# A change to a kernel

A Trainium2 kernel in raw Bass. Each change is traced through the code before it is run; then its result is given, and at the end why.

## The inputs

From the reference program:

~~~python
D_MODEL = 1024
BATCH = 1
SEQ = 512
DEPTH = 2
N_MIXERS = 2
N_A_LAYERS = (DEPTH + 1) // 2
N_B_LAYERS = DEPTH // 2
DIL_CONFIGS = ((128, 1), (512, 4), (2048, 16))
N_GROUPS = len(DIL_CONFIGS)
A_HEADS = 8
A_HEAD_DIM = 128
A_WIDTH = A_HEADS * A_HEAD_DIM
A_QKV_COLS = 3 * N_GROUPS * A_WIDTH
B_HEADS = 8
Q_LORA = 256
KV_LORA = 128
NOPE_DIM = 128
ROPE_DIM = 64
V_DIM = 128
QK_DIM = NOPE_DIM + ROPE_DIM
B_IN_COLS = Q_LORA + KV_LORA + ROPE_DIM
D_FF = 4 * D_MODEL
ROPE_THETA = 10000.0
EPS = 1e-6
Q_BLOCK = 128
NEG_FILL = -1e30
POOL_WINDOWS = (2, 4, 8, 16)
N_POOL_GROUPS = 4
POOL_GROUP_DIM = D_MODEL // 16
POOL_WIDTH = N_POOL_GROUPS * POOL_GROUP_DIM
HEAD_DIM = 64
N_Q_HEADS = D_MODEL // 128
N_KV_HEADS = 2
GROUP = N_Q_HEADS // N_KV_HEADS
Q_WIDTH = N_Q_HEADS * HEAD_DIM
KV_WIDTH = N_KV_HEADS * HEAD_DIM
WINDOW = 128
ROT_DIM = HEAD_DIM // 4
ROPE_THETA_2 = 500000.0
CONV_WIDTH = D_MODEL // 4
CONV_K = 3
N_BRANCHES = 3
FFN_K = 3
ALPHA = (2 * DEPTH) ** 0.25
def setup_inputs(seed=0):
    out = dict(first_inputs(seed))
    for name, value in second_inputs(seed + 1).items():
        if name != "x":
            out[name + "_2"] = value
    return out
def setup_inputs(seed=0):
    import zlib
    import numpy as np
    out = dict(_drawn_inputs(seed))
    spreads = {}
    factors = {'a_q_gain': 6.308,
     'a_k_gain': 5.762,
     'b_q_a_gain': 8.0,
     'b_kv_a_gain': 2.864,
     'b_q_gain': 8.0,
     'b_k_gain': 8.0,
     'pool_scale_2': 2.824,
     'attn_sinks_2': 59.568}
    for name, (base, spread) in spreads.items():
        noise = np.random.default_rng([zlib.crc32(name.encode()), seed]).standard_normal(out[name].shape)
        drawn = base * np.exp(spread * noise) if base else spread * noise
        out[name] = __import__('jax').numpy.asarray(drawn.astype(out[name].dtype))
    for name, factor in factors.items():
        out[name] = (out[name] * factor).astype(out[name].dtype)
    return out
~~~

## The kernel

This version passes the check below. Parts that the changes do not touch are left out, as marked.

~~~python
from contextlib import ExitStack, contextmanager
import numpy as np
import concourse.bass as bass
from concourse import mybir
F32 = mybir.dt.float32
F32R = mybir.dt.float32r
BF16 = mybir.dt.bfloat16
I32 = mybir.dt.int32
ALU = mybir.AluOpType
ACT = mybir.ActivationFunctionType
AX_X = mybir.AxisListType.X
P = 128
S = 512
# ... lines 14 to 30 left out
H_SCALE = 64.0 ** -0.5
# ... lines 32 to 34 left out
C_IDENT, C_ONES, C_MEAN, C_HALF, C_SWAP = (P * n for n in range(5))
# ... lines 36 to 42 left out
L_POOL, L_CONV, L_LN1G, L_LN1B, L_LN2G, L_LN2B, L_SINK = 0, 2, 8, 16, 24, 32, 40
# ... lines 44 to 46 left out
N_LALL = N_LPAR + 2 * P
# ... lines 48 to 53 left out
    for pair in range(1, M_STEPS // M_PER):
        if j == m_round_at(pair) + lag:
            return pair
H_PARTS = ((0, 3), (3, 2), (5, 2), (7, 4))
H_TWIST = {3: 2, 5: 2, 7: 2}
H_STEPS = 16
H_PAIRS = H_STEPS // 2
# ... lines 61 to 67 stand in the diff
H_LAYER = dict(slab=120, group=32 + 2 * len(H_PARTS) + H_SUMS + len(H_GATES) + 1, split=4 + 8 + 8 + 2 * UP_SETS + 8, att=16, hl=1, sq=16, ln=2, ts=2,
               up=UP_SETS - H_SUMS, tw=2 * H_SUMS)
def paired(first):
    return first in H_TWIST and first != H_PARTS[-1][0]
class Pos:
    def __init__(self, n, terms=()):
        self.n, self.terms = n, tuple(terms)
# ... lines 75 to 78 left out
    def times(self, k):
        return Pos(self.n * k, [(per * k, i) for per, i in self.terms])
    def value(self, k=0):
        v = self.n + k
        for per, i in self.terms:
            v = i * per + v
        return v
# ... lines 86 to 91 left out
class Counts:
    NAMES = ("slab", "group", "split", "sq", "qk", "att", "ts", "hl", "ln", "up", "pre", "tw")
    def __init__(self):
        self.at = {name: Pos(0) for name in self.NAMES}
    def take(self, name, k=1):
        at = self.at[name]
        self.at[name] = at + k
        return at
    @contextmanager
    def stage(self, **adds):
        start = dict(self.at)
        yield
        for name in self.NAMES:
            went = self.at[name].n - start[name].n
            assert went in (0, adds.get(name, 0)), (name, went, adds)
            self.at[name] = start[name] + adds.get(name, 0)
    @contextmanager
    def loop(self, eng, runs, adds):
        start = dict(self.at)
        with eng.Fori(0, runs) as i:
            for name in self.NAMES:
                self.at[name] = start[name].inside(adds.get(name, 0), i)
            with self.stage(**adds):
                yield i
        for name in self.NAMES:
            self.at[name] = start[name] + runs * adds.get(name, 0)
# ... lines 118 to 120 left out
            yield i
def staggered(steps, lags, *pieces):
    for j in range(steps + max(lags)):
        for lag, piece in zip(lags, pieces):
# ... lines 125 to 131 stand in the diff
def block_program(nc, n_slabs, x_in, weights, consts, tables, masks_a, swaps_a, gains, table_h, layer_in, posn, out):
    with ExitStack() as ctx:
        def sb(name, shape, dt=F32):
            return ctx.enter_context(nc.sbuf_tensor(name, shape, dt))
        def sem(name):
            return ctx.enter_context(nc.semaphore(name))
# ... lines 138 to 140 left out
        MH = sb("MH", [P, KT, S], F32R)
        ML = sb("ML", [P, KT, S], F32R)
# ... lines 143 to 147 left out
        lpar = sb("lpar", [P, N_LALL])
# ... lines 149 to 155 left out
        def tiles(at, n=1):
            return arena[:, at * S:(at + n) * S]
        def tiles3(at, n):
            return tiles(at, n).rearrange("p (n s) -> p n s", s=S)
        ident, ones = cst[:, C_IDENT:C_IDENT + P], cst[:, C_ONES:C_ONES + P]
# ... lines 161 to 170 left out
        sq_hi, sq_lo = MH[:, 6:8, :], ML[:, 6:8, :]
        rs = tiles3(11, 4)
        rsn = tiles(13)
        sq_first = tiles3(18, 8)
        sq_late = (tiles(8), tiles(9), tiles(10), tiles(14))
        xg, t1, t2 = tiles(15), tiles(16), tiles(17)
        hf = tiles3(15, NHF)
        rs_first = tiles(36)
        warm = tiles(36)
        relu = tiles3(18, 2)
        prob = tuple(tiles(18 + n) for n in range(6)) + tuple(
# ... lines 182 to 209 left out
        x_sum = [tiles(at, 2).rearrange("p (n t) -> p n t", n=4) for at in (40, 5, 7, 9)]
        t_raw = tiles(13, 4).rearrange("p (m j c) -> p m j c", m=4, j=2)
        t_hi, t_lo = (tuple(tiles_r(at + 8 * n, 4).rearrange("p (m j c) -> p m j c", m=4, j=2)
                            for n in range(2)) for at in (18, 22))
        tw_ffn, tw_up = (tiles(at, 3).rearrange("p (n t) -> p n t", t=256) for at in (40, 9))
        tw_out, up_out = tiles3(40, 2), tiles3(9, 2)
        hf2 = tiles3(11, 2)
        cosH, sinH = tiles(0), tiles(1)
        invc = tiles3(2, 2)
        mask_h = arena[:, 4 * S:4 * S + 256]
        posf = tiles(22)
# ... lines 221 to 232 left out
        up_y, up_silu, up_hf = tiles3(5, 2), tiles(7), tiles(8)
        up_raw = [tiles(at, 2).rearrange("p (n t) -> p n t", t=S) for at in (26, 28, 30, 32)]
        rest = arena_r[:, 12 * S:18 * S].rearrange("p (n t) -> p n t", t=S)[:, 0:6:5, :]
        up_sums = [(MH[:, 6:8, :], ML[:, 6:8, :])] + [
            tuple(tiles_r(at, 2).rearrange("p (n t) -> p n t", t=S) for at in pair) for pair in ((34, 36), (38, 40))] + [
            (tiles_r(42, 2).rearrange("p (n t) -> p n t", t=S), rest)]
        XT4 = XT[:, :, :].rearrange("p (n k) s -> p n k s", k=2)
        gx_raw = [tiles(at, 2).rearrange("p (n t) -> p n t", t=256) for at in (24, 26, 28, 30)]
        gx = [(HH[:, 0:KT:2, 256:S], HL[:, 0:KT:2, 256:S])] + [
            tuple(tiles_r(at, 2).rearrange("p (n t) -> p n t", t=256) for at in pair)
            for pair in ((32, 34), (36, 38), (40, 42))]
        g_raw = [tiles(at, 2).rearrange("p (m c) -> p m c", c=256) for at in (20, 22)]
        g_hi, g_lo = ([tiles_r(at, 2).rearrange("p (m c) -> p m c", c=256) for at in pair] for pair in ((28, 24), (30, 26)))
        c_raw = [tiles(at, 2).rearrange("p (m c) -> p m c", c=256) for at in (5, 7)]
        c_hi, c_lo = ([tiles_r(at, 2).rearrange("p (m c) -> p m c", c=256) for at in pair] for pair in ((36, 42), (38, 13)))
        gy_raw = [tiles(at, 2).rearrange("p (n t) -> p n t", t=256) for at in (13, 18, 20, 22)]
        gy = [tuple(x[:, 2 * m:2 * m + 2, :].rearrange("p a (b t) -> p (a b) t", t=256) for x in (MH, ML)) for m in range(4)]
        tw_conv = [tiles(at, 3).rearrange("p (n t) -> p n t", t=256) for at in (18, 20)]
        tw_gate, gate_out = tiles(13, 3).rearrange("p (n t) -> p n t", t=256), tiles3(13, 2)
        CP = 2 + S
        cx = arena[:, 24 * S:24 * S + 2 * CP].rearrange("p (n s) -> p n s", s=CP)
        qh = tiles3(27, 5)
# ... lines 255 to 262 stand in the diff
        t1H, t2H = tiles(40), tiles(41)
        turn1, turn2 = tiles3(9, 2), tiles3(40, 2)
        ps = ctx.enter_context(nc.psum_tensor("ps", [P, 8, S], F32))
        psf = ps[:, :, :].rearrange("p b s -> p (b s)")
# ... lines 267 to 282 left out
        att_s, att_m, att_e, att_n = sem("att_s"), sem("att_m"), sem("att_e"), sem("att_n")
# ... lines 284 to 286 left out
        att_t, att_c, att_o, att_h = sem("att_t"), sem("att_c"), sem("att_o"), sem("att_h")
        lat_taken = sem("lat_taken")
        mp_gained, mp_copied, mp_rope = sem("mp_gained"), sem("mp_copied"), sem("mp_rope")
        mp_turned, kr_gained, kr_turned = sem("mp_turned"), sem("kr_gained"), sem("kr_turned")
        lat_sq, lat_sum, lat_rs = sem("lat_sq"), sem("lat_sum"), sem("lat_rs")
        mp_proj, mp_sq, mp_added, mp_sum = sem("mp_proj"), sem("mp_sq"), sem("mp_added"), sem("mp_sum")
        mp_rs, mp_done, mp_v, mp_free, mp_low = sem("mp_rs"), sem("mp_done"), sem("mp_v"), sem("mp_free"), sem("mp_low")
# ... lines 294 to 300 stand in the diff
        gt_sum, gt_gate = sem("gt_sum"), sem("gt_gate")
        gy_sum, gy_hi, gy_done = sem("gy_sum"), sem("gy_hi"), sem("gy_done")
        gx_sum, gx_hi, gx_done = sem("gx_sum"), sem("gx_hi"), sem("gx_done")
        vt_ready, vt_turned = sem("vt_ready"), sem("vt_turned")
# ... lines 305 to 330 left out
        def h_width(n):
            return P if n == 0 else 2 * P
        def h_steps(pair):
            return [(s, 2 * (pair % 2) + s) for s in range(2)]
        def h_stat(pair, kind):
            at = 20 * (pair % 2) + 4 * H_STATS.index(kind)
            return col[:, at:at + 4]
        def h_turned(g, at, n):
            base = h_bank(g, 6) * S + at
            return psf[:, base:base + n]
        def h_out(g):
            base = h_bank(g, 7) * S
            return psf[:, base:base + 2 * P]
# ... lines 344 to 377 left out
        def wait_set_free(eng, g):
            eng.wait_ge(acc_free[g.mod(2)], g.div(2).times(FREE).value(FREE))
        def wait_taken(eng, g, parts=FREE):
            eng.wait_ge(acc_free[g.mod(2)], g.div(2).times(FREE).value(FREE + parts))
        def wait_used(eng, slab):
            eng.wait_ge(w_used, slab.value(1 + SLOTS))
# ... lines 384 to 427 left out
        def _(act):
# ... lines 429 to 432 left out
            def high_part(s, w=SLAB):
                n = s.mod(SLOTS)
                act.wait_ge(w_load[n], s.div(SLOTS).times(16).value(16))
# ... lines 436 to 458 left out
            def write_high(dst, src, s):
                act.wait_ge(split_src, s.value(1))
                act_f(dst, src, ACT.Copy).then_inc(split_hi, 1)
            def first_norm(gain):
# ... lines 463 to 471 left out
                def first_high(slab):
                    act.wait_ge(w_load[slab], 16)
                    act.wait_ge(w_used, slab + 1)
                    act_f(wh[:, slab, :], raw[:, slab, :], ACT.Copy).then_inc(w_hi, 1)
# ... lines 476 to 496 left out
                act_f(ones_r[:, :], ones, ACT.Copy).then_inc(ones_ready, 1)
# ... lines 498 to 554 left out
            def a_copies(g, tset, first):
                for t in (first, first + 1):
                    act_f(qk[:, 4 * tset + t, :], bank(g, t), ACT.Copy).then_inc(qk_kept, 1)
# ... lines 558 to 575 left out
            def a_next(g, n, q):
                here, s = c.take("group"), c.take("slab", 4)
# ... lines 578 to 592 left out
            def a_turned(pair, g, unit):
                act.wait_ge(ap_t, 8 * pair + unit + 1)
                act_f(pT[:, unit % 2, :], bank(g, unit % 2), ACT.Copy).then_inc(ap_c, 1)
            def a_high(pair, g, hd):
                act.wait_ge(ap_o, 2 * pair + hd + 1)
                act_f(MH[:, 2 * pair + hd, :], a_out(g, hd), ACT.Copy).then_inc(ap_h, 1)
            def a_finish(pair, g):
                here, s = c.take("group"), c.take("slab", 4)
# ... lines 601 to 613 left out
            def a_pair(pair, before, second):
# ... lines 615 to 626 left out
                act_f(vA[:, :, :], ps[:, 4 * g.mod(2):4 * g.mod(2) + 4, :], ACT.Copy).then_inc(acc_free[g.mod(2)], FREE)
# ... lines 628 to 636 left out
                act_f(vB[0:64, 1:5, :], src[64:P], ACT.Copy).then_inc(ap_v, 1)
                high_parts(s + (SLOTS + 1), 1)
                return g
            def twist_high(k):
                act.wait_ge(raw_taken, raw_read(TWIST_UNITS[k]))
                act_f(t_hi[k % 2], t_raw, ACT.Copy).then_inc(tw_hi, 1)
            def twist_copy(k, g, tw):
                act.wait_ge(tw_first, k + 1)
                act_f(tw[:, 5], tw_bank(g, 0)[:, 0], ACT.Copy).then_inc(tw_copied, 1)
            def twist_square(k, i, sp):
# ... lines 647 to 651 left out
                act_f(MH[:, 2 * i:2 * i + 2, :], tw_out, ACT.Square).then_inc(split_hi, 2)
            def scaled_highs(last_up, layer):
# ... lines 654 to 656 left out
                act_f(HH[:, 1:KT:2, 256:S], XS[:, 1:KT:2, 256:S], ACT.Copy).then_inc(xs_hi, 1)
            def sum_high(n, layer):
# ... lines 659 to 663 left out
                act_f(dst, x_sum[n], ACT.Copy).then_inc(xs_hi, 1)
            def ffn(between, layer):
                s0, k0 = c.at["slab"], c.take("tw", 12).n
                def first_quarter():
                    for half in range(2):
                        g, last = set_of(4, *((enter_scale, 3) if half == 0 else ()))
                        s = c.take("split", 4)
                        for t in range(4):
# ... lines 672 to 677 left out
                            act_f(MH[:, 4 * half + t, :], relu[:, t % 2, :], ACT.Square).then_inc(split_hi, 1)
# ... lines 679 to 714 left out
            before = None
            for pair in range(A_HEADS // 2):
                with c.stage(**A_PAIR):
                    before = a_pair(pair, before, second)
# ... lines 719 to 755 left out
            def m_key_high(b, pair, h):
                act_f(k_hi[pair % 2][h], ps[:, b, :], ACT.Copy).then_inc(mn_hi, 1)
# ... lines 758 to 835 left out
            def m_copy(j):
                act.wait_ge(att_t, (a + j).value(1))
                act_f(pTM[:, j % 2, :], ps[:, 2, :], ACT.Copy).then_inc(att_c, 1)
            def m_exp(j):
                act.wait_ge(att_m, (a + j).value(1))
                act_f(smM[j % 3], smM[j % 3], ACT.Exp, scale=q_scale(j), bias=col[:, 2 + j % 2:3 + j % 2],
                      accum_out=col[:, 4 + j % 2:5 + j % 2]).then_inc(att_e, 1)
            def m_high(j):
                act.wait_ge(att_o, (a + j).value(1))
                act_f(MH[:, j // 4, (j % 4) * P:(j % 4 + 1) * P], m_out(j), ACT.Copy).then_inc(att_h, 1)
# ... lines 846 to 861 left out
            def copy_high(s, first, g):
                for t in range(4):
                    wait_taken(act, g, t + 1)
                    act_f(HH[:, first + t, :], XT[:, first + t, :], ACT.Copy).then_inc(split_hi, 1)
# ... lines 866 to 872 left out
            def closing(nslab, beta, end=False):
# ... lines 874 to 898 left out
                if end:
                    act_f(t2H, bank(gl, 1), ACT.Copy, scale=-1.0).then_inc(off_ready, 1)
                for k, at in enumerate(HALVES):
                    act.wait_ge(ln_var, ln.times(2).value(k + 1))
# ... lines 903 to 925 left out
            def up_sum_highs(n):
                for m in range(4):
                    act.wait_ge(up_sum, n + m + 1)
                    act_f(up_sums[m][0], up_raw[m], ACT.Copy).then_inc(up_hi, 1)
            def gate_high(u):
# ... lines 931 to 934 left out
                act_f(t_hi_u, t_raw_u, ACT.Copy).then_inc(gt_hi, 1)
            def gate_sum_high(layer, m):
                act.wait_ge(gx_sum, 4 * layer + m + 1)
                act_f(gx[m][0], gx_raw[m], ACT.Copy).then_inc(gx_hi, 1)
            def set_slab():
                high_parts(c.take("slab") + SLOTS, 1)
            def gate_twisted(k, before):
                g, s, u = c.take("group", 2), c.take("slab", 4), 2 * k
                for i in range(2):
# ... lines 944 to 947 left out
                    act_f(tw_gate[:, 5], tw_bank(g + i, 0)[:, 0], ACT.Copy).then_inc(gt_copied, 1)
# ... lines 949 to 951 left out
                    if i == 0:
                        wait_taken(act, before)
# ... lines 954 to 1037 left out
            for layer in turns(c, DEPTH2, H_LAYER):
                hl = c.take("hl")
                g, last = set_of(4, done=2 if layer else 0)
                act.wait_ge(h_ready, hl.value(1))
                act.dma_start(lpar[:, :], layer_in[layer]).then_inc(layer_load, 16)
                wait_used(act, last)
                for dst, t in ((u[:, 0, 16:UP], 0), (u[:, 1, 16:UP], 1), (xc[:, 0, :], 2), (xc[:, 1, :], 3)):
                    act_f(dst, bank(g, t), ACT.Copy).then_inc(acc_free[g.mod(2)], 1)
                for m in range(4):
                    act.wait_ge(gy_sum, 4 * layer + m + 1)
                    act_f(gy[m][0], gy_raw[m], ACT.Copy).then_inc(gy_hi, 1)
                g, last = set_of(2)
                wait_used(act, last)
                act_f(qh[:, 4, :], bank(g, 0), ACT.Copy).then_inc(acc_free[g.mod(2)], 1)
                act_f(vtH, bank(g, 1), ACT.Copy).then_inc(vt_ready, 1)
                gkv = g
                def values_out():
                    act.wait_ge(vt_turned, hl.value(1))
                    vps = bank(gkv, 2).rearrange("p (t s) -> p t s", s=P)
                    act_f(vzH[:, 0, :, 0:64], vps[:, :, 0:64], ACT.Copy).then_inc(acc_free[gkv.mod(2)], 1)
                    act_f(vzH[:, 1, :, 64:P], vps[:, :, 64:P], ACT.Copy).then_inc(acc_free[gkv.mod(2)], 2)
# ... lines 1059 to 1065 left out
                for t in range(4):
                    act_f(qh[:, t, :], bank(g, t), ACT.Copy).then_inc(acc_free[g.mod(2)], 1)
                high_parts(s + 7, 1)
                g, s = c.take("group", 2), c.take("slab", 4)
                for i in range(2):
# ... lines 1071 to 1074 left out
                    act_f(tw_conv[i][:, 5], tw_bank(g + i, 0)[:, 0], ACT.Copy).then_inc(gt_copied, 1)
# ... lines 1076 to 1078 left out
                gate, s = c.take("group"), c.take("slab", 4)
                g = c.take("group")
                act.wait_ge(layer_load, hl.times(16).value(16))
                for t in range(2):
                    act.wait_ge(mix_done, hl.times(2).value(t + 1))
                    act_f(pooled[:, t, :], bank(g, t), ACT.Identity, scale=lpar[:, L_POOL + t:L_POOL + t + 1])\
# ... lines 1085 to 1087 left out
                for t in range(2):
                    act_f(MH[:, t, :], pooled[:, t, :], ACT.Copy).then_inc(split_hi, 1)
                log_and_exp()
                def gate_slab(n, low, half):
                    n, at = (s + (SLOTS + n)).mod(SLOTS), slice(512 * half, 512 * half + 512)
                    if not low:
                        act_f(wh[:, n, at], raw[:, n, at], ACT.Copy)
# ... lines 1095 to 1098 left out
                a = c.take("att", H_STEPS)
                def exps(pair, s, n):
                    if s == 0:
                        act.wait_ge(att_m, (a + 2 * pair).value(2))
                        act_f(h_stat(pair, "sink"), h_stat(pair, "gap"), ACT.Exp)
# ... lines 1104 to 1110 stand in the diff
                def turned(j):
                    w = 2 * P if j % 4 == 0 else 4 * P
                    act.wait_ge(att_t, (a + j).value(1))
                    act_f(pTH[:, j % 2, 0:w], h_turned(gate, 0, w), ACT.Copy).then_inc(att_c, 1)
# ... lines 1115 to 1153 stand in the diff
                    act_f(sg[:, t, :], sg[:, t, :], ACT.Sigmoid).then_inc(gate_ready, 1)
                merged = c.at["split"]
                for half in range(2):
                    for b, k in enumerate((1, 2, 1)):
                        if half or b:
                            before = c.at["group"] + (-1)
                            if (half, b) in H_GATES:
                                gate_twisted(10 * layer + 2 + 2 * H_GATES.index((half, b)), before)
                            else:
# ... lines 1163 to 1167 left out
                                wait_taken(act, before)
# ... lines 1169 to 1189 left out
        def _(pe):
            c = Counts()
            mm = nc.tensor.matmul
            def wait_low(s):
                slot, turns = s.mod(SLOTS), s.div(SLOTS)
                if slot >= FIRST_LOW:
                    pe.wait_ge(w_lo[slot], turns.times(16).value(16))
                elif turns.terms or turns.n:
                    pe.wait_ge(w_lo[slot], turns.times(16).value(0))
# ... lines 1199 to 1217 left out
            def features(nslab, xh, xl, ready, first=0, n_tiles=4, width=512, per_slab=2, between=None, at=1, inside=None,
                         high_ready=None, each_bank=False):
                n_k = nslab * per_slab
                def body(g, slot, k, kt):
# ... lines 1222 to 1247 left out
                    for t in range(n_tiles):
                        if each_bank and kt == 0:
                            pe.wait_ge(acc_free[g.mod(2)], g.div(2).times(FREE).value(t + 1))
# ... lines 1251 to 1456 left out
            before = None
            for pair in range(A_HEADS // 2):
                with c.stage(**A_PAIR):
                    if pair:
                        before = a_pair(pair, nothing, nothing, None, before)
                    else:
                        before = a_pair(pair, split_ready(s1), split_ready(s2), first_norm, before)
            def heads_ready(kt):
                if kt >= 6:
                    wait_taken(pe, before, 2 * (kt - 5))
# ... lines 1467 to 1559 left out
            def m_transpose(j):
                if j > 0:
                    pe.wait_ge(att_c, (a + j).value(0))
                pe.wait_ge(att_n, (a + j).value(1))
# ... lines 1564 to 1566 left out
            def m_output(j):
# ... lines 1568 to 1570 left out
                pe.wait_ge(att_c, (a + j).value(1))
# ... lines 1572 to 1616 left out
            def closing(nslab, xh, xl, end=False):
# ... lines 1618 to 1656 left out
                for k, b in enumerate((2, 0)):
                    pe.wait_ge(ln_sum, ln.times(2).value(k + 1))
                    mm(bank(gl, b)[:, HALVES[k]], mean_w, sq8[KT - 1][:, HALVES[k]], start=True, stop=True)\
                        .then_inc(ln_ms, 1)
                if end:
# ... lines 1662 to 1665 left out
                    for dst in kept:
                        mm(dst, ident, t2H, start=False, stop=True).then_inc(centred, 1)
# ... lines 1668 to 1715 left out
            for layer in turns(c, DEPTH2, H_LAYER):
                hl = c.take("hl")
# ... lines 1718 to 1720 left out
                def turn_values(g):
                    pe.wait_ge(vt_ready, hl.value(1))
                    for t in range(4):
                        op = nc.tensor.transpose(bank(g, 2)[:, t * P:(t + 1) * P], vtH[:, t * P:(t + 1) * P], ident)
# ... lines 1725 to 1730 left out
                gate, s = c.take("group"), c.take("slab", 4)
                a = c.take("att", H_STEPS)
                def gate_tiles(first, n):
                    for i in range(first, first + n):
# ... lines 1735 to 1738 left out
                        for w, x in ((wh, HH), (wh, HL), (wl, HH)):
                            op = mm(bank(gate, t), w[:, slot, at:at + P], x[:, kt, :],
                                    start=(kt == 0 and w is wh and x is HH), stop=(kt == KT - 1 and w is wl))
# ... lines 1742 to 1744 left out
                def mix():
                    g = c.take("group")
                    wait_set_free(pe, g)
                    pe.wait_ge(layer_load, hl.times(16).value(16))
                    for t in range(2):
                        pe.wait_ge(pool_ready, hl.times(2).value(t + 1))
                        mm(bank(g, t), lpar[:, L_MIX + t * P:L_MIX + (t + 1) * P], pooled[:, t, :], start=True, stop=True)\
                            .then_inc(mix_done, 1)
                def scores(pair):
                    t = pair // 2
                    if pair == 0:
                        pe.wait_ge(qh_done, hl.times(5).value(5))
                        pe.wait_ge(mix_taken, hl.times(2).value(2))
                    else:
                        pe.wait_ge(att_m, (a + 2 * pair).value(0))
                    for s, n in h_steps(pair):
                        keys = slice(max(n - 1, 0) * P, (n + 1) * P)
                        for h in range(2):
                            rows = slice(64 * h, 64 * h + 64)
                            op = mm(h_scores(gate, s, h, h_width(n)), qh[rows, t, n * P:(n + 1) * P], kH[rows, keys],
                                    start=True, stop=True)
                    op.then_inc(att_s, 2)
                def transpose(j):
                    if j > 0:
# ... lines 1769 to 1781 stand in the diff
                                at, cols = (h * per + k) * P, slice(64 * h, 64 * h + 64)
                                op = mm(h_out(gate)[cols, s * P:(s + 1) * P], vzH[:, h, n - per + 1 + k, cols],
                                        pTH[:, s, at:at + P], start=(k == 0), stop=(k == per - 1))
                    op.then_inc(att_o, 2)
                wait_set_free(pe, gate)
# ... lines 1787 to 1804 stand in the diff
                branches = ((1, 0, split_ready(s4)), (2, 2, nothing), (1, 6, split_ready(s4 + 2)))
                for half in range(2):
                    for b, (k, at, ready) in enumerate(branches):
                        if (half, b) in H_GATES:
# ... lines 1809 to 1815 left out
                        features(k, MH, ML, ready, first=at, each_bank=not half and not b)
# ... lines 1817 to 1822 left out
                closing(sets, MH, ML, layer == DEPTH2 - 1)
        @block.vector
        def _(dve):
# ... lines 1826 to 2049 left out
            def twist_raw(k, s):
                n = s.mod(SLOTS)
                for m in range(2):
                    dve.wait_ge(w_load[n + m], s.div(SLOTS).times(16).value(16))
# ... lines 2054 to 2065 left out
            def gate_raw(u, s):
                n, (t, _, _) = s.mod(SLOTS), unit(u)
                dve.wait_ge(w_load[n], s.div(SLOTS).times(16).value(16))
# ... lines 2069 to 2127 left out
            def twist_hidden(i, sp):
                dve.wait_ge(split_hi, sp.value(2 * i + 2))
                at = slice(2 * i, 2 * i + 2)
                v.tensor_tensor(ML[:, at, :], hf2, MH[:, at, :], ALU.subtract).then_inc(split_done, 2)
# ... lines 2132 to 2157 left out
            def ffn(after_first, layer):
# ... lines 2159 to 2171 left out
                def first_quarter():
                    for half in range(2):
# ... lines 2174 to 2180 left out
                        for t in range(5):
# ... lines 2182 to 2189 left out
                            if t >= 1:
                                dve.wait_ge(split_hi, (s + t).value(0))
                                v.tensor_tensor(ML[:, 4 * half + t - 1, :], hf[:, (t - 1) % NHF, :],
                                                MH[:, 4 * half + t - 1, :], ALU.subtract).then_inc(split_done, 1)
# ... lines 2194 to 2235 left out
            def normed(t, tile):
                dve.wait_ge(lat_rs, 1 + t // 2)
                return v.scalar_tensor_tensor(out=tile, in0=lat[:, t, :], scalar=par[:, gains3[t]:gains3[t] + 1],
                                              in1=rs[:, t // 2, :], op0=ALU.mult, op1=ALU.mult)
# ... lines 2240 to 2338 left out
            def m_top(j):
# ... lines 2340 to 2349 left out
                v.tensor_scalar(col[:, 2 + j % 2:3 + j % 2], col[:, j % 2:j % 2 + 1], q_scale(j), -1.0, ALU.mult, ALU.mult)\
                    .then_inc(att_m, 1)
            m_bottom = normalise_row(S, smM)
            def m_normalise(j):
                dve.wait_ge(att_e, (a + j).value(1))
                m_bottom(j).then_inc(att_n, 1)
            def m_low(j):
                dve.wait_ge(att_h, (a + j).value(1))
                at = slice((j % 4) * P, (j % 4 + 1) * P)
                v.tensor_tensor(ML[:, j // 4, at], m_out(j), MH[:, j // 4, at], ALU.subtract).then_inc(mp_low, 1)
# ... lines 2360 to 2400 left out
            def closing(nslab, scale, gamma, beta, end=False):
# ... lines 2402 to 2426 left out
                for t in range(4, KT):
                    if t == KT - 1:
                        break
                    dve.wait_ge(ln_tile, ln.times(3).value(t - 3))
# ... lines 2431 to 2461 left out
                def variance(k, b):
                    at = HALVES[k]
                    dve.wait_ge(ln_ms, ln.times(2).value(k + 1))
# ... lines 2465 to 2508 left out
            def up_twisted(first, sets, more):
                k, s, sp = c.take("tw", 2 * sets).n, c.at["slab"], c.take("split", 2 * sets)
                def low_part(i):
                    dve.wait_ge(split_hi, (sp + i).value(1))
                    v.tensor_tensor(ML[:, i, :], up_hf, MH[:, i, :], ALU.subtract).then_inc(split_done, 1)
# ... lines 2514 to 2549 left out
            def up_part(first, sets):
# ... lines 2551 to 2563 left out
                for k in range(n_twist, sets):
# ... lines 2565 to 2570 left out
                    for w in (1, 0):
                        for t in range(4):
                            if w:
                                dve.wait_ge(y_ready, n.times(4).value(t + 1))
# ... lines 2575 to 2580 left out
                    def make(t, tile):
                        dve.wait_ge(silu_ready, n.times(2).value(t + 1))
# ... lines 2583 to 2592 left out
            for layer in turns(c, DEPTH2, H_LAYER):
                hl, hl_slab = c.take("hl"), c.at["slab"]
# ... lines 2595 to 2617 left out
                def turned(tiles, taken):
                    n = len(tiles)
                    x = qh[:, tiles[0]:tiles[0] + n, :]
                    cos, sin = (table.unsqueeze(1).broadcast_to((P, n, S)) for table in (cosH, sinH))
                    wait_taken(dve, *taken)
                    v.stream_shuffle(turn2[:, 0:n, :], x, HALF_TURN)
                    v.tensor_tensor(turn1[:, 0:n, :], x, cos, ALU.mult)
                    dve.drain()
                    v.tensor_tensor(turn2[:, 0:n, :], turn2[:, 0:n, :], sin, ALU.mult)
                    dve.drain()
# ... lines 2628 to 2631 left out
                def rope_queries(t, n):
                    turned(range(t, t + n), (gq, t + n))
# ... lines 2634 to 2652 left out
                gate, _ = skip_set(4)
                c.take("group")
                wait_taken(dve, g0)
                dve.wait_ge(layer_load, hl.times(16).value(16))
# ... lines 2657 to 2659 left out
                for w in (2, 1, 0):
                    for t in range(2):
                        tap = lpar[:, L_CONV + 2 * w + t:L_CONV + 2 * w + t + 1]
# ... lines 2663 to 2670 left out
                def mixed_lows():
                    for t in range(2):
                        dve.wait_ge(split_hi, (p + t).value(1))
                        v.tensor_tensor(ML[:, t, :], pooled[:, t, :], MH[:, t, :], ALU.subtract).then_inc(split_done, 1)
                def gated():
                    for t in range(2):
                        v.tensor_tensor(hfH[:, t, :], gb[:, t, :], cy[:, t, :], ALU.mult).then_inc(split_src, 1)
                def gated_lows():
# ... lines 2679 to 2685 stand in the diff
                    held(dve, dve_held)
# ... lines 2687 to 2736 stand in the diff
                        v.tensor_tensor(HL[:, t, :], mg[:, t, :], HH[:, t, :], ALU.subtract).then_inc(split_done, 1)
                gate_input_sums(gx_raw, gx_sum)
                merged, u0 = c.at["split"], UNITS * layer + 4
                for half in range(2):
                    for b, k in enumerate((1, 2, 1)):
# ... lines 2742 to 2760 left out
                        else:
                            dve.wait_ge(gate_ready, hl.times(4).value(4))
# ... lines 2763 to 2815 left out
    for pair in range(A_HEADS // 2):
# ... lines 2817 to 2832 left out
    for pair in range(B_HEADS // 2):
# ... lines 2834 to 2940 left out
        for at, name in ((L_LN1G, "ln1_g_2"), (L_LN1B, "ln1_b_2"), (L_LN2G, "ln2_g_2"), (L_LN2B, "ln2_b_2")):
# ... lines 2942 to 2974 left out
~~~

## The check

Each version is built for the chip and then run in the instruction-level simulator with its race detector on. The run must end, and the outputs must be finite and agree with the reference within bounds. A version can fail by a data race, a semaphore race, a deadlock, NaN or inf, wrong values, a read of memory that it has not written, or a refusal by the build. The simulator fills memory that was never written with NaN and refuses most reads of bytes that still belong to an earlier tile.

## Change 1, to the kernel above

~~~diff
--- before.py
+++ after.py
@@ -61,7 +61,7 @@
 H_STATS = ("most", "less", "sum", "sink", "gap")
 HALVES = (slice(0, 256), slice(256, 512))
 HALF_TURN = [i + 8 if i < 8 else i - 8 if i < 16 else i for i in range(32)]
-GATE_LEAD = 10
+GATE_LEAD = 9
 END_ORDER = (0, 1, 2, 4, 5, 6, 7, 3)
 H_SUMS = sum(H_TWIST.values())
 H_GATES = ((0, 2), (1, 0), (1, 1), (1, 2))
@@ -125,7 +125,9 @@
             if 0 <= j - lag < steps:
                 piece(j - lag)
 def gate_tiles_at(pair):
-    return (4, 0, 0) if pair == 0 else (3, 0, 0) if pair == 1 else (1, 1, 0) if pair < H_PAIRS else (1, 1, 1)
+    ends = {0: (3, 0, 0), 1: (4, 0, 0), 2: (0, 2, 1), 3: (0, 1, 1), H_PAIRS: (0, 1, 2), H_PAIRS + 1: (0, 1, 1),
+            H_PAIRS + 2: (2, 0, 0)}
+    return ends.get(pair, (0, 1, 0))
 def add_waits(eng, sem, pos, k=0):
     if pos.terms or pos.n + k > 0:
         eng.wait_ge(sem, pos.value(k))
@@ -255,8 +257,7 @@
         kH = tiles(32)
         vzH = tiles(34, 2).rearrange("p (h t s) -> p h t s", h=2, s=P)
         vtH = tiles(36)
-        smH = tuple(tiles(at) for at in (36, 37, 38, 15))
-        out_raw = tiles(41)
+        smH = tuple(tiles(at) for at in (36, 37, 38, 15, 42, 43))
         pTH = tiles3(39, 2)
         rsH, dsq = tiles(37), tiles(38)
         sq8 = tuple(tiles(at) for at in (20, 21, 22, 23, 21, 13, 14, 15))
@@ -294,7 +295,6 @@
         mn_hi, mn_low = sem("mn_hi"), sem("mn_low")
         ang_ready, trig_ready = sem("ang_ready"), sem("trig_ready")
         pool_ready, mix_done, mix_taken = sem("pool_ready"), sem("mix_done"), sem("mix_taken")
-        low_done = sem("low_done")
         qh_done = sem("qh_done")
         gate_ready, att_out = sem("gate_ready"), sem("att_out")
         gt_hi, gt_low, gt_first, gt_copied = sem("gt_hi"), sem("gt_low"), sem("gt_first"), sem("gt_copied")
@@ -1104,7 +1104,7 @@
                     w = h_width(n)
                     for h in range(2):
                         at = slice(2 * s + h, 2 * s + h + 1)
-                        p = smH[(2 * pair + s) % 4][:, h * w:(h + 1) * w]
+                        p = smH[(2 * pair + s) % 6][:, h * w:(h + 1) * w]
                         op = act_f(p, p, ACT.Exp, scale=H_SCALE, bias=h_stat(pair, "less")[:, at],
                                    accum_out=h_stat(pair, "sum")[:, at])
                     op.then_inc(att_e, 1)
@@ -1115,39 +1115,37 @@
                 def high(pair):
                     act.wait_ge(att_o, (a + 2 * pair).value(2))
                     at = slice(2 * (pair % 2) * P, 2 * (pair % 2) * P + 2 * P)
-                    if pair >= 2:
-                        act.wait_ge(low_done, hl.times(H_STEPS).value(2 * pair - 2))
-                    act_f(out_raw[:, at], h_out(gate), ACT.Copy).then_inc(att_out, 2)
-                    act.drain()
-                    act_f(MH[:, 2 + pair // 2, at], out_raw[:, at], ACT.Copy).then_inc(att_h, 2)
+                    act_f(MH[:, 2 + pair // 2, at], h_out(gate), ACT.Copy).then_inc(att_h, 2)
                 def raw_gates(first):
                     for t in (first, first + 1):
                         act_f(sg[:, t, :], bank(gate, t), ACT.Copy).then_inc(acc_free[gate.mod(2)], 1)
-                for pair in range(H_PAIRS + 2):
-                    if pair >= 2:
-                        high(pair - 2)
-                    for k, n in h_steps(pair):
-                        if pair < H_PAIRS:
-                            exps(pair, k, n)
-                        if 1 <= pair <= H_PAIRS:
-                            turned(2 * pair - 2 + k)
-                    if pair == H_PAIRS:
-                        wait_used(act, s + 3)
-                        raw_gates(0)
-                        raw_gates(2)
-                    if pair == 0:
+                for pair in range(1, H_PAIRS + 3):
+                    if pair <= H_PAIRS:
+                        exps(pair - 1, *h_steps(pair - 1)[0])
+                    if pair >= 3:
+                        high(pair - 3)
+                    if 2 <= pair < H_PAIRS + 2:
+                        turned(2 * pair - 4)
+                    if pair <= H_PAIRS:
+                        exps(pair - 1, *h_steps(pair - 1)[1])
+                    if 2 <= pair < H_PAIRS + 2:
+                        turned(2 * pair - 3)
+                    if pair == 1:
                         high_part(s + SLOTS)
                         less_high_part(s + SLOTS)
-                    if pair == 1:
+                    if pair == H_PAIRS + 1:
                         for t in range(2):
                             write_high(MH[:, 6 + t, :], hfH[:, t, :], p + (2 + t))
-                    for n, at in ((1, 2), (2, 6)):
+                    for n, at in ((1, 4), (2, 8)):
                         if pair == at:
                             act.wait_ge(w_load[(s + (SLOTS + n)).mod(SLOTS)], (s + (SLOTS + n)).div(SLOTS).times(16).value(16))
                             act.wait_ge(w_used, (s + (SLOTS + n)).value(1))
                         if at <= pair < at + 2:
                             for half in range(2):
                                 gate_slab(n, pair > at, half)
+                wait_used(act, s + 3)
+                raw_gates(0)
+                raw_gates(2)
                 high_parts(s + (SLOTS + 3), 1)
                 act.drain()
                 for t in range(4):
@@ -1769,13 +1767,13 @@
                         pe.wait_ge(att_c, (a + j).value(0))
                     pe.wait_ge(att_n, (a + j).value(1))
                     for b in range(2 if j % 4 == 0 else 4):
-                        op = nc.tensor.transpose(h_turned(gate, b * P, P), smH[j % 4][:, b * P:(b + 1) * P], ident)
+                        op = nc.tensor.transpose(h_turned(gate, b * P, P), smH[j % 6][:, b * P:(b + 1) * P], ident)
                     op.then_inc(att_t, 1)
                 def outputs(pair):
-                    pe.wait_ge(att_c, (a + 2 * pair).value(2))
                     if pair > 0:
                         pe.wait_ge(att_out, hl.times(H_STEPS).value(2 * pair))
                     for s, n in h_steps(pair):
+                        pe.wait_ge(att_c, (a + 2 * pair).value(s + 1))
                         per = h_width(n) // P
                         for k in range(per):
                             for h in range(2):
@@ -1787,18 +1785,18 @@
                 gate_tiles(0, 6)
                 mix()
                 done = gate_tiles(6, GATE_LEAD - 6)
-                for pair in range(H_PAIRS + 2):
-                    tiles_at = gate_tiles_at(pair) if pair <= H_PAIRS else (0, 0, 0)
+                for pair in range(H_PAIRS + 3):
+                    tiles_at = gate_tiles_at(pair)
                     if pair < H_PAIRS:
                         scores(pair)
-                    if pair >= 2:
-                        outputs(pair - 2)
+                    if pair >= 3:
+                        outputs(pair - 3)
                     done = gate_tiles(done, tiles_at[0])
-                    if 1 <= pair <= H_PAIRS:
-                        transpose(2 * pair - 2)
+                    if 2 <= pair < H_PAIRS + 2:
+                        transpose(2 * pair - 4)
                     done = gate_tiles(done, tiles_at[1])
-                    if 1 <= pair <= H_PAIRS:
-                        transpose(2 * pair - 1)
+                    if 2 <= pair < H_PAIRS + 2:
+                        transpose(2 * pair - 3)
                     done = gate_tiles(done, tiles_at[2])
                 assert done == 32
                 s4 = c.take("split", 4)
@@ -2679,7 +2677,7 @@
                     for t in range(2):
                         dve.wait_ge(split_hi, (p + (2 + t)).value(1))
                         v.tensor_tensor(ML[:, 6 + t, :], hfH[:, t, :], MH[:, 6 + t, :], ALU.subtract).then_inc(split_done, 1)
-                beside = {0: (mixed_lows, gated), 1: (gated_lows,)}
+                beside = {0: (mixed_lows,), H_PAIRS: (gated,)}
                 a = c.take("att", H_STEPS)
                 def most(pair):
                     dve.wait_ge(att_s, (a + 2 * pair).value(2))
@@ -2687,50 +2685,49 @@
                     for k, n in h_steps(pair):
                         w = h_width(n)
                         for h in range(2):
-                            v.tensor_tensor_reduce(out=smH[(2 * pair + k) % 4][:, h * w:(h + 1) * w],
+                            v.tensor_tensor_reduce(out=smH[(2 * pair + k) % 6][:, h * w:(h + 1) * w],
                                                    in0=h_scores(gate, k, h, w), in1=mask_h[:, 256 - w:256], scale=1.0,
                                                    scalar=NEG, op0=ALU.add, op1=ALU.max,
                                                    accum_out=h_stat(pair, "most")[:, 2 * k + h:2 * k + h + 1])
-                def stats(here, before):
-                    if here is not None:
-                        at = L_SINK + 2 * (here // 2)
-                        sink = lpar[:, at:at + 2].unsqueeze(1).broadcast_to((P, 2, 2))
-                        mx, gap = (h_stat(here, kind).rearrange("p (s h) -> p s h", h=2) for kind in ("most", "gap"))
-                    if before is not None:
-                        den = h_stat(before, "sum")
-                        dve.wait_ge(att_e, (a + 2 * before).value(2))
-                        v.tensor_tensor(den, den, h_stat(before, "sink"), ALU.add)
+                def stats(pair):
+                    at = L_SINK + 2 * (pair // 2)
+                    sink = lpar[:, at:at + 2].unsqueeze(1).broadcast_to((P, 2, 2))
+                    mx, gap = (h_stat(pair, kind).rearrange("p (s h) -> p s h", h=2) for kind in ("most", "gap"))
                     dve.drain()
-                    if here is not None:
-                        v.scalar_tensor_tensor(out=mx, in0=mx, scalar=H_SCALE, in1=sink, op0=ALU.mult, op1=ALU.max)
-                    if before is not None:
-                        v.reciprocal(den, den)
+                    v.scalar_tensor_tensor(out=mx, in0=mx, scalar=H_SCALE, in1=sink, op0=ALU.mult, op1=ALU.max)
                     dve.drain()
-                    if here is not None:
-                        v.tensor_tensor(gap, sink, mx, ALU.subtract)
-                        v.tensor_scalar(h_stat(here, "less"), h_stat(here, "most"), -1.0, None, ALU.mult).then_inc(att_m, 2)
-                    if before is not None:
-                        for k, n in h_steps(before):
-                            w = h_width(n)
-                            for h in range(2):
-                                p = smH[(2 * before + k) % 4][:, h * w:(h + 1) * w]
-                                op = v.tensor_scalar(p, p, den[:, 2 * k + h:2 * k + h + 1], None, ALU.mult)
-                            op.then_inc(att_n, 1)
+                    v.tensor_tensor(gap, sink, mx, ALU.subtract)
+                    v.tensor_scalar(h_stat(pair, "less"), h_stat(pair, "most"), -1.0, None, ALU.mult).then_inc(att_m, 2)
+                def normed(pair):
+                    den = h_stat(pair, "sum")
+                    dve.wait_ge(att_e, (a + 2 * pair).value(2))
+                    v.tensor_tensor(den, den, h_stat(pair, "sink"), ALU.add)
+                    dve.drain()
+                    v.reciprocal(den, den)
+                    dve.drain()
+                    for k, n in h_steps(pair):
+                        w = h_width(n)
+                        for h in range(2):
+                            p = smH[(2 * pair + k) % 6][:, h * w:(h + 1) * w]
+                            op = v.tensor_scalar(p, p, den[:, 2 * k + h:2 * k + h + 1], None, ALU.mult)
+                        op.then_inc(att_n, 1)
                 def low_parts(pair):
                     dve.wait_ge(att_h, (a + 2 * pair).value(2))
                     at = slice(2 * (pair % 2) * P, 2 * (pair % 2) * P + 2 * P)
                     t = 2 + pair // 2
-                    v.tensor_tensor(ML[:, t, at], out_raw[:, at], MH[:, t, at], ALU.subtract).then_inc(low_done, 2)
-                for pair in range(H_PAIRS + 2):
+                    v.tensor_tensor(ML[:, t, at], h_out(gate), MH[:, t, at], ALU.subtract).then_inc(att_out, 2)
+                for pair in range(H_PAIRS + 3):
+                    if 2 <= pair < H_PAIRS + 2:
+                        normed(pair - 2)
                     if pair < H_PAIRS:
                         most(pair)
-                    if pair <= H_PAIRS:
-                        stats(pair if pair < H_PAIRS else None, pair - 1 if pair else None)
+                        stats(pair)
                     for work in beside.get(pair, ()):
                         work()
-                    if pair >= 2:
-                        low_parts(pair - 2)
+                    if pair >= 3:
+                        low_parts(pair - 3)
                 dve.sem_inc(acc_free[1 - gate.mod(2)], FREE)
+                gated_lows()
                 def merged_low(s, first):
                     for t in range(first, first + 4):
                         dve.wait_ge(split_hi, (s + t).value(1))
~~~

### Trace

1. The diff in order.
 - `GATE_LEAD` goes from 10 to 9, and `gate_tiles_at` gets a new table.
 - `smH` grows from 4 to 6 tiles (42 and 43 added). `out_raw` (tile 41) and the semaphore `low_done` go.
 - ACT: index `% 6`; `high` copies PSUM straight into `MH`; the loop is shifted by one; `write_high` moves to trip 9; `raw_gates` moves after the loop.
 - PE: `smH[j % 6]`; `outputs` waits `att_c` per step; outputs lag 3, transposes lag 2.
 - DVE: `stats` splits into `stats` and `normed`; `low_parts` reads `h_out` and increments `att_out`; `gated` moves to trip 8, `gated_lows` after the loop.

2. Gate tiles. Lead is 9. Trips 0 to 3 add 3, 4, 3, 2 (total 21), trips 4 to 7 add one each (25), and trips 8, 9, 10 add 3, 2, 2 (32). `assert done == 32` holds. Trip 10 is in `range(H_PAIRS + 3)`.

3. Does ACT wait for slabs PE cannot finish? Each slab serves 8 tiles. ACT trip 1 needs tile 7, which the lead covers. Trip 4 needs tile 15, issued by PE trip 1 (16 done). Trip 8 needs tile 23, issued by PE trip 6 (24 done). `wait_used(act, s + 3)` needs tile 31 from PE trip 10. It now stands after ACT's `high(7)`, while PE trip 10 needs only `outputs(7)` before it. No cycle there.

4. Main pipeline on a middle trip, 5.
 - PE runs `scores(5)` (needs `att_m` of 10, from `stats(4)`), `outputs(2)` (needs `att_c` of 5 then 6, from ACT trip 4; `att_out` of 4, from `low_parts(1)` on DVE trip 4), then `transpose(6)` and `transpose(7)`.
 - DVE runs `normed(3)` (`att_e` of 8, both steps on ACT trip 4), `most(5)`, `stats(5)`, `low_parts(2)`.
 - ACT runs `exps(4)` step 0, `high(2)`, `turned(6)`, `exps(4)` step 1, `turned(7)`.
 - `transpose(7)` needs `turned(6)`, preceded only by `exps(4)` step 0 and `high(2)`; both need earlier work.

 First trips: ACT starts at 1 with `exps(0)`, after DVE `stats(0)`; PE trip 2 transposes j = 0 and 1 after `normed(0)`. Last: PE trip 9 does `outputs(6)` and transposes 14 and 15; trip 10 does `outputs(7)`, then ACT `high(7)` and DVE `low_parts(7)`. Every wait points backward.

5. Reuse of `smH`. Pair 3 takes slots 0 and 1, last used by pair 0. `most(3)` waits `att_s` for `scores(3)` on PE trip 3; transposes 0 and 1 were on PE trip 2. The Trainium skill's tensor-engine page states matmuls start and complete in program order, and transposes are matmuls, so the earlier reads are over. `normed(0)` and the pair 0 exps precede those transposes through `att_n`. Closed, for every pair.

6. Who else holds tiles 42 and 43? `c_hi[1]` is at 42, read by convolution matmuls before the attention; `most(2)`, the first writer of slot 4, waits for a later matmul's `att_s`. `gx[3]` and `up_sums[3]` come after attention, and `low_parts(7)` ends a chain behind every transpose. Tiles 42 and 43 already lie in the arena. Some aliases, `hfH`, `gb`, `cy` and `sg` among them, have definitions left out.

7. `col` statistics hold two pairs. Does `stats(2)` spoil pair 0? DVE runs `normed(0)` before `most(2)`, and ACT writes `sum` and `sink` for pair 2 only after `att_m` of pair 2, from `stats(2)`, whose drains follow. `normed(0)` has waited for both `att_e`, so pair 0's `less` and `gap` reads are done. Within `normed`, drains separate the add, the reciprocal and the scaling. Closed.

8. `pTH[:, j % 2]`: `turned(4)` overwrites what `outputs(1)` reads for j = 2. PE trip 4 issues `outputs(1)` before `transpose(4)`, whose `att_t` the copy awaits; in-order completion closes it. The bank of `h_turned` is guarded by `transpose` waiting `att_c` for every earlier j.

9. Output bank. ACT reads `h_out`, then increments `att_h`; DVE waits it, reads the same bank, then increments `att_out` by 2; `outputs(pair)` waits `2 * pair`. So ACT read, DVE read and PE write never overlap, as the PSUM page's bank rule requires. `att_out` has a single incrementing engine, 16 per layer, matching `hl.times(H_STEPS)`. The subtract has one PSUM input and one SBUF input, the form `m_low` uses, and its `F32R` output is as before. The two wait steps only split the group by step: step 1's `start` clears bits after step 0's group is complete, so no partial sum is lost.

10. `low_done` had its only printed wait and increment in removed lines. `out_raw` likewise.

11. Gated part. `gated` on DVE trip 8 raises `split_src`; ACT trip 9 writes `MH[:, 6 + t]` and raises `split_hi`; `gated_lows` comes after the DVE loop. Does PE consume `MH` 6 and 7 too early? The third branch carries `split_ready(s4 + 2)`, behind the two mixed lows in the same order. The middle branch carries `nothing`, but the group after the first branch's, which comes ahead of it on PE, uses the other PSUM set, freed by `dve.sem_inc(acc_free[1 - gate.mod(2)], FREE)`, still after the last `low_parts`. First branch needs only mixed lows and `raw_gates`. The ACT trip 9 wait depends on DVE trip 8, which reaches `gated` after `normed(6)` and `low_parts(4)`: no cycle.

12. Could the later `gated` meet changed operands? `hfH` would conflict if it lay in tiles 42 and 43: DVE at trip 8 knows only `att_e` of pair 6, whose last exp precedes `turned(11)` on ACT, so `transpose(11)` reading slot 5 is not proven finished. `sg` would conflict if it overlapped `hfH`, since `raw_gates` and `gated_lows` are unordered. The definitions are among the lines left out; no printed line places either there.

13. Weighing. Counts, pipeline order, buffer reuse and the shared PSUM bank all close. The riskiest new access is the DVE read of `h_out` beside PE and ACT, closed by `att_h` and by `outputs` waiting `att_out`. The remaining risk is an aliased tile behind the moved `gated`, which would appear as a data race. The forecast is a pass.

Verdict before the run: it passes the check (chance of passing: 75 in 100).

### Result

The version failed with a data race.

~~~text
PsumBankConflict: PSUM bank conflict (core 0): PE WRITE(ps) and the earlier DVE READ(ps) both use PSUM bank 3, partitions 0-31, and nothing orders them: the earlier instruction is DVE instruction #1542 and engine PE is only synchronized with DVE instructions through #1541.
Prior Instruction I-24888 : DVE TensorTensor out=[dt.float32r@ML_set+2816:[[4096, 128], [1, 256]]] in=[dt.float32@ps_set+1536:[[4096, 128], [1, 256]], dt.float32r@MH_set+2816:[[4096, 128], [1, 256]]] op=AluOpType.subtract  update:S[att_out]+=2
Current Instruction I-14599 :  PE Matmult out=[dt.float32@ps_set+1536:[[4096, 128], [1, 512]]] in=[dt.float32r@HH_set:[[4096, 128], [1, 512]], dt.float32r@wh_set+3456:[[4096, 128], [1, 128]]] start_tensor_calc=True stop_tensor_calc=False tile_size=(128, 128) tile_position=(0, 0) 
~~~

## Trying a fix

The DVE read is `low_parts(7)`: `ML` offset 2816 is 5 * 512 + 256, the second half of tile 5, and `ps` offset 1536 is bank 3. The PE write opens a new 512-column sum there from `HH`, likely the middle branch's gate. That set is released by `dve.sem_inc(acc_free[1 - gate.mod(2)], FREE)`, which carries no completion of the subtract issued before it. `outputs(7)` waits only for the first 14 counts of `att_out`, so nothing covers DVE #1542. Formerly the last PSUM reader was ACT, and the wait on `att_h` covered it; reading `h_out(gate)` in `low_parts` broke that. The release must follow completion: DVE has to wait for all 16 counts of `att_out` first. A PE wait would leave the release itself untrue.

~~~diff
--- before.py
+++ after.py
@@ -2727,4 +2727,5 @@
                     if pair >= 3:
                         low_parts(pair - 3)
+                dve.wait_ge(att_out, hl.times(H_STEPS).value(H_STEPS))
                 dve.sem_inc(acc_free[1 - gate.mod(2)], FREE)
                 gated_lows()
~~~

Eight calls of `low_parts` add 2 each, so 16 per layer is exact, and the next layer's increments come later on the same engine. The wait needs only `low_parts(7)`, whose chain through `att_h` and `outputs(7)` lies behind it, so no cycle arises. It orders DVE #1542 before the release. The remaining risk is a fault hidden behind this one, such as an alias of `hfH` or `sg` in left-out lines around the later `gated_lows`. Chance of passing: 80 in 100.

The patched version passed the check.

The run confirms that waiting for all 16 counts of `att_out` closes the reported conflict; the patched version was not run on a chip. It cures the fault: the release follows the subtract's own completion increment. It keeps the whole change. The wait did not have to stand on DVE: a PE wait for the same 16 counts before its write would order the two as well, although the release would still come early. Naming the middle branch's gate was a guess at left-out lines. The definition of `h_bank` is left out too, so the printed lines alone do not place bank 3 in the released set; the message and the passing run fit it.

## Why change 1 failed

Per the Trainium skill's PSUM page, an increment attached to an engine instruction fires on its completion, whereas sequencer instructions such as semaphore ops wait only for earlier instructions to be dispatched. The subtract's `att_out` is of the first kind, and `dve.sem_inc` is of the second.

Before the change, `low_parts` read only SBUF, and its `att_h` wait put ACT's last read of the bank before the release.

Without the wait the chip is exposed: that page gives `PSUM_COLLISION` and wrong read data when such accesses coincide.

The trace in hindsight. Step 11 went wrong. It noted that the set is "freed by `dve.sem_inc(acc_free[1 - gate.mod(2)], FREE)`, still after the last `low_parts`", taking program order for completion. Step 9 checked `att_out` only between pairs and concluded that the DVE read and a PE write "never overlap"; it left out the write that follows pair 7. Step 13 then closed the very access that failed.

Three printed places would have shown it: the new operand `h_out(gate)` in `low_parts`, the `sem_inc` directly after the loop, and `outputs` waiting for at most 14 of the layer's 16 counts.

Step 12's possible race over the moved `gated` did not show: the patched version keeps that placement and passed. The recounted gate tiles (32), the slab needs and the pipeline waits in steps 2 to 4 hold.

To carry over. Where a standalone semaphore increment releases a buffer, check for each earlier access to that buffer, read or write, that something orders its completion before the buffer is used again. Check the last trip's release as well as the reuse between trips.
